# A change to a kernel

A Trainium2 kernel in Tile. Each change is traced through the code before it is run; then its result is given, and at the end why.

## The inputs

From the reference program:

~~~python
D_MODEL = 1024
BATCH = 1
SEQ = 256
DEPTH = 2
W_LRU = D_MODEL // 2
LRU_BLOCKS = 8
LRU_C = 8.0
CONV_K = 4
SSM_HEAD_DIM = 64
SSM_D_INNER = D_MODEL
SSM_HEADS = SSM_D_INNER // SSM_HEAD_DIM
SSM_GROUPS = 2
SSM_STATE = 128
SSM_CHUNK = 128
SSM_CONV_CH = SSM_D_INNER + 2 * SSM_GROUPS * SSM_STATE
ATTN_HEAD_DIM = 64
ATTN_Q_HEADS = (D_MODEL // 2) // ATTN_HEAD_DIM
ATTN_KV_HEADS = 2
WINDOW = 128
ATTN_BLOCK = WINDOW
MIX_WIDTH = W_LRU + SSM_D_INNER + ATTN_Q_HEADS * ATTN_HEAD_DIM
_SEG = (W_LRU, W_LRU,
        SSM_D_INNER, SSM_CONV_CH, SSM_HEADS,
        ATTN_Q_HEADS * ATTN_HEAD_DIM,
        ATTN_KV_HEADS * ATTN_HEAD_DIM,
        ATTN_KV_HEADS * ATTN_HEAD_DIM)
IN_COLS = sum(_SEG)
SPLIT_POINTS = tuple(int(v) for v in np.cumsum(_SEG)[:-1])
PEER_HEADS = 8
PEER_NKEYS = 128
PEER_EXPERTS = PEER_NKEYS * PEER_NKEYS
PEER_DKEY = 128
PEER_TOPK = 16
PEER_CHUNK = 128
DN_ALPHA = (2 * DEPTH) ** 0.25
DN_BETA = (8 * DEPTH) ** -0.25
LN_EPS = 1e-5
~~~

The reference program's inputs, by name, type and shape:

~~~text
x: float32 [1, 256, 1024]
emb_ln_g: float32 [1024]
emb_ln_b: float32 [1024]
w_in: float32 [2, 1024, 4368]
rg_conv_w: float32 [2, 4, 512]
rg_conv_b: float32 [2, 512]
rg_wa: float32 [2, 8, 64, 64]
rg_ba: float32 [2, 512]
rg_wx: float32 [2, 8, 64, 64]
rg_bx: float32 [2, 512]
rg_lambda: float32 [2, 512]
ssm_conv_w: float32 [2, 4, 1536]
ssm_conv_b: float32 [2, 1536]
ssm_dt_bias: float32 [2, 16]
ssm_a_log: float32 [2, 16]
ssm_d: float32 [2, 16]
ssm_norm_g: float32 [2, 1024]
attn_sinks: float32 [2, 8]
w_out: float32 [2, 2048, 1024]
ln1_g: float32 [2, 1024]
ln1_b: float32 [2, 1024]
peer_wq: float32 [2, 1024, 1024]
peer_keys: float32 [2, 2, 128, 64]
peer_u: float32 [2, 16384, 1024]
peer_v: float32 [2, 16384, 1024]
ln2_g: float32 [2, 1024]
ln2_b: float32 [2, 1024]
~~~

## The kernel

This version passes the check below. Parts that the changes do not touch are left out, as marked.

~~~python
from contextlib import ExitStack
import concourse.bass as bass
import concourse.tile as tile
from concourse import mybir
from concourse._compat import with_exitstack
F32 = mybir.dt.float32
F32R = mybir.dt.float32r
BF16 = mybir.dt.bfloat16
F16 = mybir.dt.float16
U32 = mybir.dt.uint32
AF = mybir.ActivationFunctionType
OP = mybir.AluOpType
AX = mybir.AxisListType
D = 1024
SEQ = 256
DEPTH = 2
KD = D // 128
EPS = 1e-5
ALPHA = float((2 * DEPTH) ** 0.25)
NEG = -1e30
N_XBC, N_Z, N_RGX, N_RGG, N_QKV = 12, 8, 4, 4, 6
N_IN = 1 + N_XBC + N_Z + N_RGX + N_RGG + N_QKV
N_OUT = 16
N_WQ = 8
N_W = N_IN + N_OUT + N_WQ
_PP = {}
# ... lines 27 to 31 left out
PPW = _off
_RB = {"dtb": (0, 16), "alog": (16, 16), "dsk": (32, 16), "sink": (48, 8)}
RBW = 56
R_RAW = 4
LOOK = 2
HEAD = 3
GS = float(2 ** 15)
PACE = 1.4
@with_exitstack
def trunk(ctx, tc, x, wst, ut, vr, pp_d, rb_d, lnrow, bd_d, keys_d, out):
    nc = tc.nc
    PE, ACT, DVE, POOL, SP = nc.tensor, nc.scalar, nc.vector, nc.gpsimd, nc.sync
    const = ctx.enter_context(tc.tile_pool(name="const", bufs=1))
    hpool = ctx.enter_context(tc.tile_pool(name="hpool", bufs=1))
    stream = ctx.enter_context(tc.tile_pool(name="stream", bufs=1))
    psum = ctx.enter_context(tc.tile_pool(name="psum", bufs=1, space=bass.MemoryType.PSUM))
    dram = ctx.enter_context(tc.tile_pool(name="dram", bufs=1, space=bass.MemoryType.DRAM))
    items = []
    index = {}
    def item(key, ap, kind="w"):
        index[key] = len(items)
        items.append((ap, kind))
    h_dram = []
    for l in range(DEPTH):
        hd = dram.tile([2, 128, D], F32, name=f"hd{l}")
        h_dram.append(hd)
    def row(i):
        return bass.AP(tensor=lnrow.tensor, offset=lnrow.offset + i * D, ap=[[0, 128], [1, D]])
    for l in range(DEPTH):
        for i in range(N_IN + N_OUT):
            item(("w", l, i), wst[l, i])
        item(("g1", l), row(2 + 4 * l), "r")
        item(("b1", l), row(3 + 4 * l), "r")
        for i in range(N_IN + N_OUT, N_W):
            item(("w", l, i), wst[l, i])
        for j in range(128):
            item(("u", l, j), ut[l, j])
        for j in range(128):
            item(("v", l, j), vr[l, :, j])
        for tb in range(2):
            item(("h", l, tb), h_dram[l][tb], "r")
        item(("g2", l), row(4 + 4 * l), "r")
        item(("b2", l), row(5 + 4 * l), "r")
    on_pool = set()
    for l in range(DEPTH):
        on_pool.update(index["w", l, i] for i in (0, 1, 14, 16, 18, N_IN + N_OUT, N_IN + N_OUT + 1))
        on_pool.update(index["u", l, j] for j in range(2, 52) if j % 3)
    st = dict(nd=0, ns=0)
    raws, splits, done = {}, {}, set()
    def pump_dma():
        first = 0
        while st["nd"] < len(items):
            n = st["nd"]
            if n - R_RAW >= 0 and (n - R_RAW) not in done:
                return
            raw = stream.tile([128, D], F32, name="raw", bufs=R_RAW)
            SP.dma_start(out=raw, in_=items[n][0])
            raws[n] = raw
            st["nd"] += 1
    def pump_split(upto):
        while st["ns"] <= min(upto, len(items) - 1):
            n = st["ns"]
            if items[n][1] == "w":
                pump_dma()
                if n not in raws:
                    return
                raw = raws.pop(n)
                hi = stream.tile([128, D], F32R, name="hi", bufs=LOOK + 1)
                lo = stream.tile([128, D], F32R, name="lo", bufs=LOOK + 1)
                ACT.activation(hi, raw, AF.Copy)
                (POOL if n in on_pool else DVE).tensor_tensor(lo, raw, hi.bitcast(F32), op=OP.subtract)
                splits[n] = (hi, lo)
                done.add(n)
                pump_dma()
            st["ns"] += 1
    def weights(key, ahead=True):
        n = index[key]
        pump_split(n)
        if ahead:
            pump_split(n + LOOK)
        return splits.pop(n)
    def rawtile(key):
        n = index[key]
        pump_dma()
        return raws[n]
    def rawdone(key):
        n = index[key]
        raws.pop(n)
        done.add(n)
        pump_dma()
    mixp = tc.tile_pool(name="mix0", bufs=1)
    mix = mixp.__enter__()
    jp = mix.tile([128, 128], F32, name="jp")
    POOL.iota(jp, pattern=[[1, 128]], base=0, channel_multiplier=-1, allow_small_or_imprecise_dtypes=True)
    ident = const.tile([128, 128], F32, name="ident")
    POOL.tensor_scalar(ident, jp, 0.0, None, op0=OP.is_equal)
    iota2 = const.tile([128, 128, 2], F16, name="iota2")
    iota16 = const.tile([128, 16, 16], BF16, name="iota16")
    identb = const.tile([128, 128], BF16, name="identb")
    tri_le = const.tile([128, 128], F32, name="tri_le")
    tri_gt = const.tile([128, 128], F32, name="tri_gt")
    tri_gr = const.tile([128, 128], F32R, name="tri_gr")
    mask0 = const.tile([128, 4, 128], BF16, name="mask0")
    mask1 = const.tile([128, 2, 2, 128], BF16, name="mask1")
    pp = const.tile([128, DEPTH, PPW], F32, name="pp")
    rb = const.tile([128, DEPTH, RBW], F32, name="rb")
    kbd = const.tile([128, DEPTH, 128], F32, name="kbd")
    def P(name, l, i, n=1):
        o, _ = _PP[name]
        return pp[:, l, o + i:o + i + n]
    def RB(name, l):
        o, w = _RB[name]
        return rb[:, l, o:o + w]
    def make_consts():
        POOL.iota(iota2, pattern=[[1, 128], [0, 2]], base=0, channel_multiplier=0, allow_small_or_imprecise_dtypes=True)
        POOL.iota(iota16, pattern=[[1, 16], [0, 16]], base=0, channel_multiplier=0, allow_small_or_imprecise_dtypes=True)
        POOL.tensor_scalar(identb, jp, 0.0, None, op0=OP.is_equal)
        POOL.tensor_scalar(tri_le, jp, 0.0, None, op0=OP.is_ge)
        POOL.tensor_scalar(tri_gt, jp, 0.0, None, op0=OP.is_lt)
        POOL.tensor_scalar(tri_gr, jp, 0.0, None, op0=OP.is_lt)
        for i in range(4):
            POOL.tensor_scalar(mask0[:, i, :], jp, 0.0, NEG, op0=OP.is_gt, op1=OP.mult)
        for i in range(2):
            POOL.tensor_scalar(mask1[:, i, 0, :], jp, 0.0, NEG, op0=OP.is_le, op1=OP.mult)
            POOL.tensor_scalar(mask1[:, i, 1, :], jp, 0.0, NEG, op0=OP.is_gt, op1=OP.mult)
    def load_params():
        POOL.dma_start(out=pp, in_=pp_d.rearrange("l p w -> p l w"))
        POOL.dma_start(out=rb, in_=bass.AP(tensor=rb_d.tensor, offset=rb_d.offset,
                                           ap=[[0, 128], [RBW, DEPTH], [1, RBW]]))
        for i in range(2):
            SP.dma_start(out=kbd[i * 64:(i + 1) * 64, :, :], in_=keys_d[:, i].rearrange("l d k -> d l k"))
    def mm(ps, lhsT, rhs, start, stop):
        PE.matmul(ps, lhsT, rhs, start=start, stop=stop)
    def bank(shape, name="w"):
        return psum.tile(shape, F32, name="w", bufs=4)
    def acc_bank():
        return psum.tile([128, 512], F32, name="acc", bufs=4)
    def layer_norm(h, pool, pre, gb, store, nxt=None, final=False, after=None, unit=1.0):
        ring = isinstance(gb[0], tuple)
        g, b = (rawtile(k) for k in gb) if ring else gb
        with tc.high_priority():
            hT = layer_norm_(h, pool, pre, g, b, store, nxt and index[nxt], final, after, unit)
        for k in gb if ring else ():
            rawdone(k)
        return hT
    warm = const.tile([128, 2], F32, name="warm")
    def load_sqrt(src):
        ACT.activation(warm[:, 1:2], src.bitcast(F32), AF.Sqrt, scale=0.0)
    def layer_norm_(h, pool, pre, g, b, store, nxt, final, after, unit):
        hT = None
        if not final:
            hTh = hpool.tile([128, KD, SEQ], F32R, name="hTh")
            hTl = hpool.tile([128, KD, SEQ], F32R, name="hTl")
            hT = (hTh, hTl)
        xg = pool.tile([128, 2, D], F32, name="sz")
        sq = pool.tile([128, 2, D], F32, name="xdt")
        sm = pool.tile([128, 2, 2], F32, name="ln_sm")
        mv = pool.tile([128, 2, 2], F32, name="ln_mv")
        nw = pool.tile([128, 2, 4], F32, name="ln_nw")
        stats = pool.tile([128, 2, 2, 6], F32, name="ln_st") if pre is None else None
        half = [slice(0, 512), slice(512, 1024)]
        pss = {}
        def n4(tb):
            return (nw[:, tb, i:i + 1] for i in range(4))
        def r(tb, c):
            if pre is None:
                DVE.bn_stats(stats[:, tb, c, :], h[:, tb, half[c]])
            else:
                pre(tb, c, sm[:, tb, c:c + 1])
        def mean(tb):
            if pre is None:
                DVE.bn_aggr(mv[:, tb, :], stats[:, tb].rearrange("p c s -> p (c s)"))
            else:
                DVE.tensor_scalar(mv[:, tb, 0:1], sm[:, tb, 0:1], sm[:, tb, 1:2], -1.0 / D, op0=OP.add, op1=OP.mult)
                ACT.activation(sq[:, tb, :], h[:, tb, :], AF.Square, bias=mv[:, tb, 0:1], accum_out=mv[:, tb, 1:2])
        def var(tb):
            v, s, y, t = n4(tb)
            if pre is None:
                DVE.tensor_scalar(v, mv[:, tb, 1:2], EPS, None, op0=OP.add)
            else:
                DVE.tensor_scalar(v, mv[:, tb, 1:2], 1.0 / (D * unit * unit), EPS, op0=OP.mult, op1=OP.add)
            ACT.activation(s, v, AF.Sqrt)
        def s1(tb, c):
            DVE.scalar_tensor_tensor(xg[:, tb, half[c]], h[:, tb, half[c]], mv[:, tb, 0:1], g[:, half[c]],
                                     op0=OP.subtract if pre is None else OP.add, op1=OP.mult)
        def nr(tb, i):
            v, s, y, t = n4(tb)
            if i == 0:
                DVE.reciprocal(y, s)
            elif i == 1:
                DVE.scalar_tensor_tensor(t, y, v, y, op0=OP.mult, op1=OP.mult)
            elif i == 2:
                DVE.tensor_scalar(t, t, -0.5 / unit, 1.5 / unit, op0=OP.mult, op1=OP.add)
            else:
                DVE.tensor_tensor(y, y, t, op=OP.mult)
        def s2(tb, c):
            v, s, y, t = n4(tb)
            DVE.scalar_tensor_tensor(h[:, tb, half[c]], xg[:, tb, half[c]], y, b[:, half[c]], op0=OP.mult, op1=OP.add)
            if final:
                SP.dma_start(out=store[tb][:, half[c]], in_=h[:, tb, half[c]])
                return
            ps = bank([128, 4, 128])
            for i in range(4):
                k = c * 4 + i
                PE.transpose(ps[:, i, :], h[:, tb, k * 128:(k + 1) * 128], ident)
            pss[tb, c] = ps
            ACT.activation(hTh[:, c * 4:c * 4 + 4, tb * 128:(tb + 1) * 128], ps, AF.Copy)
        def lo(tb, c):
            if not final:
                o = (slice(None), slice(c * 4, c * 4 + 4), slice(tb * 128, (tb + 1) * 128))
                DVE.tensor_tensor(hTl[o], pss[tb, c], hTh[o].bitcast(F32), op=OP.subtract)
        def p(i):
            if not final:
                pump_split(nxt + i)
        order = LN_ORDER[0 if pre is None else 2 if final else 1]
        with tc.manual_schedule(engines={DVE.engine, ACT.engine}):
            for f, *a in order:
                dict(r=r, m=mean, v=var, s=s1, n=nr, o=s2, l=lo, p=p)[f](*a)
            if after:
                after()
        if store is not None and not final:
            for tb in range(2):
                SP.dma_start(out=store[tb], in_=h[:, tb, :])
        return hT
    def seq(t):
        return [(w[0],) + tuple(int(ch) for ch in w[1:]) for w in t.split()]
    LN_ORDER = (
        seq("r00 r01 m0 v0 s00 s01 n00 r10 n01 r11 n02 m1 n03 v1 o00 o01 s10 n10 s11 n11 l00 n12 p1 n13 o10 o11 l01 l10 l11 p2"),
        seq("r00 r01 m0 s00 s01 v0 r10 n00 r11 n01 m1 n02 n03 o00 v1 o01 s10 n10 s11 n11 n12 n13 p1 o10 o11 l00 l01 l10 l11 p2"),
        seq("r00 r01 m0 s00 s01 v0 n00 n01 n02 r10 n03 r11 m1 s10 s11 v1 o00 n10 o01 n11 n12 n13 o10 o11"))
    class Background:
        def __init__(self):
            self.q = []
        def add(self, g):
            self.q.append(g)
        def step(self, n=1):
            while n and self.q:
                try:
                    next(self.q[0])
                    n -= 1
                except StopIteration:
                    self.q.pop(0)
        def drain(self):
            while self.q:
                self.step(1)
    def proj_T(w, hT, ps, first=False):
        hi, lo = w
        hTh, hTl = hT
        if first:
            for n, (a, b) in enumerate(((hi, hTh), (lo, hTh), (hi, hTl))):
                for k in range(KD):
                    mm(ps, a[:, k * 128:(k + 1) * 128], b[:, k, :], n == 0 and k == 0, n == 2 and k == KD - 1)
            return
        for k in range(KD):
            s = slice(k * 128, (k + 1) * 128)
            mm(ps, hi[:, s], hTh[:, k, :], k == 0, False)
            mm(ps, hi[:, s], hTl[:, k, :], False, False)
            mm(ps, lo[:, s], hTh[:, k, :], False, k == KD - 1)
    def newton_rsqrt(pool, v, n):
        s = pool.tile([128, n], F32, name="rs_s")
        y = pool.tile([128, n], F32, name="rs_y")
        ACT.activation(s, v, AF.Sqrt)
        DVE.reciprocal(y, s)
        DVE.tensor_tensor(s, y, y, op=OP.mult)
        DVE.tensor_tensor(s, s, v, op=OP.mult)
        DVE.tensor_scalar(s, s, -0.5, 1.5, op0=OP.mult, op1=OP.add)
        DVE.tensor_tensor(y, y, s, op=OP.mult)
        return y
    def log1p_exp_neg_abs(pool, o, xin, n, tag):
        a = pool.tile([128, n], F32, name=tag + "_a")
        e = pool.tile([128, n], F32, name=tag + "_e")
        q = pool.tile([128, n], F32, name=tag + "_q")
        ACT.activation(a, xin, AF.Abs)
        ACT.activation(e, a, AF.Exp, scale=-1.0)
        DVE.tensor_scalar(a, e, 2.0, None, op0=OP.add)
        DVE.reciprocal(a, a)
        DVE.tensor_tensor(e, e, a, op=OP.mult)
        DVE.tensor_tensor(a, e, e, op=OP.mult)
# ... lines 310 to 312 left out
        DVE.scalar_tensor_tensor(q, q, 1.0, e, op0=OP.add, op1=OP.mult)
        DVE.tensor_scalar(o, xin, 0.0, None, op0=OP.max)
        DVE.scalar_tensor_tensor(o, q, 2.0, o, op0=OP.mult, op1=OP.add)
    def layer_consts(l, mix):
        av = mix.tile([128, 16], F32, name="av")
        sp4 = mix.tile([128, 4], F32, name="sp4")
        sp8 = mix.tile([128, 4], F32, name="sp8")
        sp2 = mix.tile([128, 4], F32, name="sp2")
        hba = mix.tile([128, 8], F32, name="hba")
        lamn = mix.tile([128, 4], F32, name="lamn")
        ACT.activation(av, RB("alog", l), AF.Exp)
        DVE.tensor_scalar(lamn, P("lam", l, 0, 4), -1.0, None, op0=OP.mult)
        log1p_exp_neg_abs(mix, sp8, lamn, 4, "lm")
        DVE.tensor_scalar(sp2, sp8, 2.0, None, op0=OP.mult)
        DVE.tensor_scalar(sp4, sp8, -4.0, None, op0=OP.mult)
        DVE.tensor_scalar(hba, P("rba", l, 0, 8), 0.5, None, op0=OP.mult)
        return av, sp2, sp4, hba
    def mixer(l, mix, h, hT, pre):
        hTh, hTl = hT
        bg, bg2 = Background(), Background()
        yTh = mix.tile([128, 16, SEQ], F32R, name="yTh")
        yTl = mix.tile([128, 16, SEQ], F32R, name="yTl")
        xs = mix.tile([128, N_XBC, SEQ], F32, name="xs")
        dt = mix.tile([128, 2, 16], F32, name="dt")
        da = mix.tile([128, 2, 16], F32, name="da")
        das = mix.tile([128, 2, 2, 16], F32R, name="das")
        av, sp2, sp4, hba = pre if pre else layer_consts(l, mix)
        bda = mix.tile([128, 2, 4, 128], F32, name="bda")
        DVE.memset(bda, 0.0)
        for i in range(2):
            for hf in range(2):
                (POOL if l else SP).dma_start(out=bda[hf * 64:(hf + 1) * 64, i, :, hf * 64:(hf + 1) * 64],
                               in_=bd_d[l, i, hf].rearrange("b c d -> c b d"))
        odec = mix.tile([128, 2, 16], F32, name="odec")
        def dt_task(ps):
            dtT = mix.tile([16, SEQ], F32, name="dtT")
            ACT.activation(dtT, ps[0:16, :], AF.Copy)
            pd = bank([128, 2, 16])
            for tb in range(2):
                PE.transpose(pd[:, tb, :], dtT[:, tb * 128:(tb + 1) * 128], ident[0:16, 0:16])
            yield
            DVE.tensor_tensor(dt, pd, RB("dtb", l)[:, None, :].to_broadcast([128, 2, 16]), op=OP.add)
            dr = mix.tile([128, 2, 16], F32, name="dt_raw")
            DVE.tensor_copy(dr, dt)
            log1p_exp_neg_abs(mix, dt.rearrange("p a b -> p (a b)"), dr.rearrange("p a b -> p (a b)"), 32, "sp")
            DVE.scalar_tensor_tensor(da, dt, -1.0, av[:, None, :].to_broadcast([128, 2, 16]),
                                     op0=OP.mult, op1=OP.mult)
            ACT.activation(das[:, 0], da, AF.Copy)
            DVE.tensor_tensor(das[:, 1], da, das[:, 0].bitcast(F32), op=OP.subtract)
            yield
            yield
        def conv(o, xp, w0, bias=None):
            if bias is None:
                DVE.tensor_scalar(o, xp[:, 0:SEQ], w0(0), None, op0=OP.mult)
            else:
                DVE.tensor_scalar(o, xp[:, 0:SEQ], w0(0), bias, op0=OP.mult, op1=OP.add)
            for i in range(1, 4):
                DVE.scalar_tensor_tensor(o, xp[:, i:i + SEQ], w0(i), o, op0=OP.mult, op1=OP.add)
        pads = []
        for i in range(4):
            xp_ = mix.tile([128, SEQ + 4], F32, name=f"xp{i}")
            POOL.memset(xp_[:, 0:4], 0.0)
            pads.append(xp_[:, 1:SEQ + 4])
        def ssm_conv(blk, xp):
            conv(xs[:, blk, :], xp, lambda i: P("scw", l, blk * 4 + i))
            ACT.activation(xs[:, blk, :], xs[:, blk, :], AF.Silu, bias=P("scb", l, blk))
            yield
        y = mix.tile([128, 2, D], F32, name="y")
        xdt = mix.tile([128, 2, D], F32, name="xdt")
        cbm = mix.tile([128, 2, 2, 128], F32, name="cbm")
        bnat = mix.tile([128, 2, 128], F32, name="bnat")
        sz = mix.tile([128, 2, D], F32, name="sz")
        hd = lambda ap: ap.rearrange("p (h d) -> p h d", d=64)
        bc = lambda ap, n: ap[:, :, None].to_broadcast([128, n, 64])
        def ssm_core():
# ... lines 388 to 432 left out
            for g in range(2):
# ... lines 434 to 437 left out
                tmp = mix.tile([128, 512], F32, name="yoff")
# ... lines 439 to 441 left out
            def seg(c, q):
                srs = []
                for i in range(2):
                    sr = mix.tile([128, 4, 128], F32R, name="sr", bufs=2)
                    DVE.tensor_tensor(sr, tri_le[:, None, :].to_broadcast([128, 4, 128]),
                                      das[:, i, c, q * 4:q * 4 + 4, None].bitcast(F32).to_broadcast([128, 4, 128]),
                                      op=OP.mult)
                    srs.append(sr)
                return srs
            def dec(sr):
                ps = bank([128, 512])
                for i in range(2):
                    mm(ps, tri_gr, sr[i].rearrange("p a b -> p (a b)"), i == 0, i == 1)
                e = mix.tile([128, 4, 128], F32, name="dece", bufs=2)
                ACT.activation(e.rearrange("p a b -> p (a b)"), ps, AF.Exp)
                return e
# ... lines 458 to 481 left out
        def ssm_final():
            ss = mix.tile([128, 4], F32, name="ss")
            for tb in range(2):
                DVE.tensor_tensor(y[:, tb, :], y[:, tb, :], sz[:, tb, :], op=OP.mult)
                yield
                for g in range(2):
                    cs = slice(g * 512, (g + 1) * 512)
                    ACT.activation(sz[:, tb, cs], y[:, tb, cs], AF.Square,
                                   accum_out=ss[:, tb * 2 + g:tb * 2 + g + 1])
            yield
            DVE.tensor_scalar(ss, ss, 1.0 / 512.0, EPS, op0=OP.mult, op1=OP.add)
            r = newton_rsqrt(mix, ss, 4)
            yield
            for tb in range(2):
                for g in range(2):
                    cs = slice(g * 512, (g + 1) * 512)
                    DVE.tensor_scalar(y[:, tb, cs], y[:, tb, cs], r[:, tb * 2 + g:tb * 2 + g + 1], None, op0=OP.mult)
                yield
            for bp in range(4):
                ps = bank([128, 2, 2, 128])
                for i in range(2):
                    b = bp * 2 + i
                    for tb in range(2):
                        PE.transpose(ps[:, i, tb, :], y[:, tb, b * 128:(b + 1) * 128], ident)
                yield
                for i in range(2):
                    b = bp * 2 + i
                    src = ps[:, i].rearrange("p a b -> p (a b)")
                    ACT.activation(yTh[:, 8 + b, :], src, AF.Copy, scale=P("ng", l, b))
                    DVE.scalar_tensor_tensor(yTl[:, 8 + b, :], src, P("ng", l, b), yTh[:, 8 + b, :].bitcast(F32),
                                             op0=OP.mult, op1=OP.subtract)
                yield
        xc = mix.tile([128, 4, SEQ], F32, name="xc")
        gg = mix.tile([128, 4, SEQ], F32, name="gg")
        rr = mix.tile([128, 4, SEQ], F32, name="rr")
        ii = mix.tile([128, 4, SEQ], F32, name="ii")
        aa = mix.tile([128, 4, SEQ], F32, name="aa")
        def rg_conv(blk, xp):
            conv(xc[:, blk, :], xp, lambda i: P("rgw", l, blk * 4 + i), P("rgb", l, blk))
            yield
# ... lines 522 to 557 left out
        qT = mix.tile([128, 4, SEQ], F32, name="qT")
        kT = mix.tile([128, SEQ], F32, name="kT")
        vT = mix.tile([128, SEQ], F32, name="vT")
        vn = mix.tile([128, 2, 128], F32, name="vn")
        def attn():
# ... lines 563 to 568 left out
            small = mix.tile([128, 4, 2, 8], F32, name="at_small")
# ... lines 570 to 572 left out
            def shape(n):
                return 4 // (n + 1), 128 * (n + 1)
            def heads(ap, n, s_):
                per, _ = shape(n)
                return ap.rearrange("p (v h) -> p v h", v=2)[:, :, s_ * per:(s_ + 1) * per]
# ... lines 578 to 590 left out
            def stage_b(n, s_):
                per, w = shape(n)
                pr = mix.tile([128, 2, 512], F32, name="probs", bufs=2)
                for kv, ps in enumerate(state[n, s_]):
# ... lines 595 to 599 left out
                    for i in range(per):
                        ACT.activation(pr[:, kv, i * w:(i + 1) * w], ps[:, i, :],
                                       AF.Exp, bias=ng[:, n, h0 + i:h0 + i + 1], scale=0.125,
                                       accum_out=rs[:, n, h0 + i:h0 + i + 1])
                e = heads(es[:, n, :], n, s_)
                DVE.tensor_tensor(e, heads(sink, n, s_), heads(ng[:, n, :], n, s_), op=OP.add)
                ACT.activation(e, e, AF.Exp)
                state[n, s_] = pr
            def stage_c(n, s_):
                pr = state[n, s_]
                per, w = shape(n)
                r = heads(rs[:, n, :], n, s_)
                DVE.tensor_tensor(r, r, heads(es[:, n, :], n, s_), op=OP.add)
                DVE.reciprocal(r, r)
                prf = pr.rearrange("p v (h w) -> p v h w", w=w)
                DVE.tensor_tensor(prf, prf, r[:, :, :, None].to_broadcast([128, 2, per, w]), op=OP.mult)
            def stage_d(n, s_):
                pr = state[n, s_]
                pTs = []
                for x in range(2):
                    pt = bank([128, 4, 128])
                    for i in range(4):
                        src = pr[:, x, i * 128:(i + 1) * 128] if n == 0 else \
                            pr[:, i // 2, (i % 2) * 256 + x * 128:(i % 2) * 256 + x * 128 + 128]
                        PE.transpose(pt[:, i, :], src, ident)
                    pT = mix.tile([128, 512], F32, name="pT", bufs=2)
                    ACT.activation(pT, pt.rearrange("p a b -> p (a b)"), AF.Copy)
                    pTs.append(pT)
                state[n, s_] = pTs
            def stage_e(n, s_):
                qs = slice(n * 128, (n + 1) * 128)
                per, w = shape(n)
                pTs = state.pop((n, s_))
                po = bank([128, per, 128])
                with tc.manual_schedule(engines={PE.engine}):
                    for kk in range(n + 1):
                        for kv in range(2):
                            hs = slice(kv * 64, (kv + 1) * 64)
                            src = pTs[kv] if n == 0 else pTs[kk][:, kv * 256:(kv + 1) * 256]
                            mm(po[hs].rearrange("p a b -> p (a b)"), vn[:, kk, hs], src, kk == 0, kk == n)
                ys = slice(4 + s_ * per, 4 + (s_ + 1) * per)
                ACT.activation(yTh[:, ys, qs], po, AF.Copy)
                DVE.tensor_tensor(yTl[:, ys, qs], po, yTh[:, ys, qs].bitcast(F32), op=OP.subtract)
            for st_, u in ("a0 b0 a1 c0 b1 d0 a2 c1 e0 b2 d1 c2 e1 d2 e2").split():
                dict(a=stage_a, b=stage_b, c=stage_c, d=stage_d, e=stage_e)[st_](*units[int(u)])
                yield
        order = [8, 9, 10, 11, 0, 1, 2, 3, 4, 5, 6, 7]
        for n, blk in enumerate(order):
            ps = bank([128, SEQ])
            proj_T(weights(("w", l, n if n < 4 else n + 1)), hT, ps, n == 0)
            xp = pads[n % 4]
            ACT.activation(xp[:, 3:3 + SEQ], ps, AF.Copy)
            bg.add(ssm_conv(blk, xp))
            bg.step(1)
            if n == 3:
                ps = bank([128, SEQ])
                proj_T(weights(("w", l, 4)), hT, ps)
                dtt = dt_task(ps)
            if n == 4:
# ... lines 659 to 663 left out
        for blk in range(4):
            ps = bank([128, SEQ])
            proj_T(weights(("w", l, n0 + blk)), hT, ps)
            ACT.activation(pads[blk][:, 3:3 + SEQ], ps, AF.Copy)
            for _ in rg_conv(blk, pads[blk]):
                pass
            bg.step(RX)
        n0 += N_RGX
        for blk in range(4):
            ps = bank([128, SEQ])
            proj_T(weights(("w", l, n0 + blk)), hT, ps)
            ACT.activation(gg[:, blk, :], ps, AF.Copy)
            bg.step(RA)
        n0 += N_RGG
        bg2.add(rg_core())
        for i in range(6):
            ps = bank([128, SEQ])
            proj_T(weights(("w", l, n0 + i)), hT, ps)
            dst = qT[:, i, :] if i < 4 else (kT if i == 4 else vT)
            ACT.activation(dst, ps, AF.Copy)
            bg.step(RA)
            bg2.step(RB2)
        n0 += N_QKV
        bg2.add(attn())
        for nh in range(2):
            pz = [acc_bank() for _ in range(2)]
            for kp in range(4):
                hi, lo = weights(("w", l, n0 + nh * 4 + kp))
                for kk in range(2):
                    k = kp * 2 + kk
                    cs = slice(kk * 512, (kk + 1) * 512)
                    for tb in range(2):
                        ts = slice(tb * 128, (tb + 1) * 128)
                        mm(pz[tb], hTh[:, k, ts], hi[:, cs], k == 0, False)
                        mm(pz[tb], hTh[:, k, ts], lo[:, cs], False, False)
                        mm(pz[tb], hTl[:, k, ts], hi[:, cs], False, k == KD - 1)
                bg.step(RA)
                bg2.step(RB2)
            for tb in range(2):
                ACT.activation(sz[:, tb, nh * 512:(nh + 1) * 512], pz[tb], AF.Silu)
        n0 += N_Z
        bg.add(ssm_final())
        po = [[acc_bank() for _ in range(2)] for _ in range(2)]
        oorder = list(range(0, 16))
        def out_mm(i, kb, w, tb):
            hi, lo = w
            ts = slice(tb * 128, (tb + 1) * 128)
            for nh in range(2):
                cs = slice(nh * 512, (nh + 1) * 512)
                mm(po[tb][nh], yTh[:, kb, ts], hi[:, cs], i == 0, False)
                mm(po[tb][nh], yTh[:, kb, ts], lo[:, cs], False, False)
                mm(po[tb][nh], yTl[:, kb, ts], hi[:, cs], False, i == N_OUT - 1)
        for i, kb in enumerate(oorder):
            if i == N_OUT - HEAD:
                break
            need = {0: "rg_core", 4: "attn", 8: "ssm_final"}.get(kb)
            w = weights(("w", l, n0 + i))
            while need and any(g.__name__ == need for g in bg.q + bg2.q):
                (bg if need == "ssm_final" else bg2).step(1)
            for tb in range(2):
                out_mm(i, kb, w, tb)
            bg.step(RA)
            bg2.step(RB2)
        bg.drain()
        last = [(i, weights(("w", l, n0 + i), False)) for i in range(N_OUT - HEAD, N_OUT)]
        load_sqrt(last[0][1][0][:, 0:1])
        for tb in range(2):
            for i, w in last:
                out_mm(i, oorder[i], w, tb)
        return po
    RA, RB2, RX = 2, 2, 1
    def peer(l, pool, hT):
        hTh, hTl = hT
        act = pool.tile([128, 64, SEQ, 2], F32, name="act")
        TG = 4
        ijT = pool.tile([128, SEQ // TG, 2, TG], F16, name="ijT")
        gT = pool.tile([128, SEQ // TG, 2, TG], F16, name="gT")
        def view(slot, n):
            return act.rearrange("p a t e -> p (a t e)")[:, slot * SEQ:(slot + n) * SEQ]
        qT = view(120, 8).rearrange("p (a b) -> p a b", b=SEQ)
        for hh in range(8):
            ps = bank([128, SEQ])
            proj_T(weights(("w", l, N_IN + N_OUT + hh)), hT, ps, hh == 0)
            ACT.activation(qT[:, hh, :], ps, AF.Copy)
        scs = [view(104 + 8 * tb, 8).rearrange("p (h i k) -> p h i k", i=2, k=128) for tb in range(2)]
        for tb in range(2):
            for hq in range(2):
                ps = [bank([128, 4, 128]) for _ in range(2)]
                with tc.manual_schedule(engines={PE.engine}):
                    for hh in range(4):
                        for i in range(2):
                            hs = slice(i * 64, (i + 1) * 64)
                            mm(ps[i][:, hh, :], qT[hs, hq * 4 + hh, tb * 128:(tb + 1) * 128], kbd[hs, l, :],
                               True, True)
                for i in range(2):
                    ACT.activation(scs[tb][:, hq * 4:hq * 4 + 4, i, :], ps[i], AF.Copy)
        def top16(vals, idx, src):
            DVE.max(vals[:, 0:8], src)
            DVE.max_index(idx[:, 0:8], vals[:, 0:8], src)
            DVE.match_replace(src, vals[:, 0:8], src, -3e38)
            DVE.max(vals[:, 8:16], src)
            DVE.max_index(idx[:, 8:16], vals[:, 8:16], src)
        def routing(tb, stage):
# ... lines 767 to 777 left out
            fp = view(base + 6, 1)[:, 0:128]
            sm = view(base + 6, 1)[:, 128:144]
            ex = view(base + 7, 1)[:, 0:128].rearrange("p (h k) -> p h k", k=16)
            gr = view(base + 7, 1)[:, 128:256]
# ... lines 782 to 791 left out
            if stage == 2:
                yield from select(tb, tf, pab, bs, bp, px, py, fx, fy, fp, sm, ex, gr, oh, tx)
                return
            DVE.tensor_copy(tf, ti)
# ... lines 796 to 802 left out
            for hh in range(8):
                top16(bs[:, hh, :], bp[:, hh * 16:hh * 16 + 16], cand[:, hh, :])
                yield
        def select(tb, tf, pab, bs, bp, px, py, fx, fy, fp, sm, ex, gr, oh, tx):
            DVE.tensor_tensor(ex, bs, bs[:, :, 0:1].to_broadcast([128, 8, 16]), op=OP.subtract)
            yield
            ACT.activation(ex, ex, AF.Exp)
# ... lines 810 to 814 left out
            yield
            DVE.scalar_tensor_tensor(fx, fy, 12.0, fx, op0=OP.subtract, op1=OP.max)
            DVE.tensor_scalar(fy, fx, 4.0, 48.0, op0=OP.mult, op1=OP.add)
            DVE.scalar_tensor_tensor(fy, fx, 16.0, fy, op0=OP.mult, op1=OP.min)
            DVE.tensor_copy(pab[:, 0, :], fx)
            DVE.tensor_tensor(pab[:, 1, :], fp, fy, op=OP.subtract)
            DVE.tensor_reduce(sm[:, 0:8], ex, axis=AX.X, op=OP.add)
            DVE.reciprocal(sm[:, 8:16], sm[:, 0:8])
            DVE.tensor_tensor(ex, ex, sm[:, 8:16, None].to_broadcast([128, 8, 16]), op=OP.mult)
            yield
            gs = slice(tb * 128 // TG, (tb + 1) * 128 // TG)
            grp = lambda ap: ap.rearrange("p (g t) -> p g t", t=TG)
            for i in range(2):
                ACT.activation(tx, tf[:, :, i, :, None].to_broadcast([128, 8, 16, 16]).rearrange("p h a k -> p a h k"),
                               AF.Copy)
                DVE.tensor_tensor(oh.rearrange("p a (h k) -> p a h k", k=16),
                                  pab[:, i, None, :].to_broadcast([128, 16, 128]).rearrange("p a (h k) -> p a h k", k=16),
                                  iota16[:, :, None, :].to_broadcast([128, 16, 8, 16]), op=OP.is_equal)
                yield
                DVE.tensor_tensor(oh, oh, tx.rearrange("p a h k -> p a (h k)"), op=OP.mult)
# ... lines 835 to 849 left out
        def gates(t0):
            g = t0 // TG
            eq = pool.tile([128, 2, TG // 2, 128, 2], F16, name="eq", bufs=2)
            A = pool.tile([128, 2, TG // 2, 128, 2], F16, name="ga", bufs=2)
            sh = [128, TG, 128, 2]
            def pairs(ap):
                return ap.rearrange("p c (a e) -> p (c a) e", e=2)[:, :, None, :].to_broadcast(sh)
            DVE.tensor_tensor(eq.rearrange("p c a k e -> p (c a) k e"), iota2[:, None, :, :].to_broadcast(sh),
                              pairs(ijT[:, g]), op=OP.is_equal)
            DVE.tensor_tensor(A.rearrange("p c a k e -> p c (a k) e"),
                              eq[:, 0].rearrange("p a k e -> p (a k) e")[:, None].to_broadcast([128, 2, TG * 64, 2]),
                              pairs(gT[:, g]), op=OP.mult)
            return A, eq
        def wmm(A, eq):
            ps = bank([128, TG, 128])
            for i in range(TG):
                for c in range(2):
                    mm(ps[:, i, :], A[:, c, i // 2, :, i % 2], eq[:, 1, i // 2, :, i % 2], c == 0, c == 1)
            return ps
        def apply(t0, ps):
            c = state["c"]
            v = act[:, :, t0:t0 + TG, :].rearrange("p a t e -> p t a e")
            g = ps.rearrange("p t (a e) -> p t a e", e=2)
            c //= 2
            if c > 0:
                DVE.tensor_tensor(v[:, :, 0:c], v[:, :, 0:c], g[:, :, 0:c], op=OP.mult)
            if c < 64:
                ACT.activation(v[:, :, c:64], g[:, :, c:64], AF.Copy)
            state["t"] = t0 + TG
        def wgen():
            prev = {}
            ng = SEQ // TG
            for i in range(ng + 2):
                if i < ng:
                    prev[i] = gates(i * TG)
                if 0 <= i - 1 < ng:
                    prev[i - 1] = wmm(*prev[i - 1])
                if i >= 2:
                    apply((i - 2) * TG, prev.pop(i - 2))
                state["n"] = i + 1
                yield
        def uevac(jp_, ps):
            j = jp_ * 2
            a = act[:, jp_].rearrange("p t e -> p e t")
            t = state["t"]
            if t > 0:
                ACT.activation(ps[:, :, 0:t], ps[:, :, 0:t], AF.Gelu)
                DVE.tensor_tensor(a[:, :, 0:t], a[:, :, 0:t], ps[:, :, 0:t], op=OP.mult)
            if t < SEQ:
                ACT.activation(a[:, :, t:SEQ], ps[:, :, t:SEQ], AF.Gelu)
            state["c"] = j + 2
        def route():
# ... lines 902 to 905 left out
            for _ in routing(1, 0):
                more = next(choice, 0) is None
                yield 1.5 if more else 1.0
            for _ in choice:
                yield 0.5
# ... lines 911 to 920 left out
        for jp_ in range(64):
            ps = psum.tile([128, 2, SEQ], F32, name="acc", bufs=4)
            for i in range(2):
                j = jp_ * 2 + i
                proj_T(weights(("u", l, j)), hT, ps[:, i, :])
                if steps:
                    credit += PACE
                    while steps and credit > 0:
                        w = next(steps, None)
                        if w is None:
                            steps, credit = None, 0.0
                            order.__exit__(None, None, None)
                        else:
                            credit -= w
                else:
                    credit += min(1.0, (SEQ // TG + 3 - state["n"]) / (128 - j))
                    if credit >= 1:
# ... lines 938 to 940 left out
        bg.drain()
        po = [[acc_bank() for _ in range(2)] for _ in range(2)]
        early = [[pool.tile([128, w], F32R, name=nm, bufs=2) for _ in range(2)]
                 for nm, w in (("eq", 512), ("ga", 512))]
        ring = []
        def gslot(jp_):
            if jp_ < 2:
                return early[jp_]
            if not ring:
                ring.extend(hpool.tile([128, 4, 2 * SEQ], F32R, name=nm) for nm in ("hTh", "hTl"))
            return [r[:, jp_ % 4, :] for r in ring]
        def gsplit(jp_):
            gh, gl = gslot(jp_)
            gh, gl = (g.rearrange("p (e t) -> p e t", e=2) for g in (gh, gl))
            src = act[:, jp_].rearrange("p t e -> p e t")
            ACT.activation(gh, src, AF.Copy)
            DVE.tensor_tensor(gl, src, gh.bitcast(F32), op=OP.subtract)
        for jp_ in range(2):
            gsplit(jp_)
        def v_mm(j, w, tb):
            hi, lo = w
            o = (j % 2) * SEQ + tb * 128
            a, b = (g[:, o:o + 128] for g in gslot(j // 2))
            for nh in range(2):
                cs = slice(nh * 512, (nh + 1) * 512)
                mm(po[tb][nh], a, hi[:, cs], j == 0, False)
                mm(po[tb][nh], a, lo[:, cs], False, False)
                mm(po[tb][nh], b, hi[:, cs], False, j == 127)
        for j in range(128 - HEAD):
            if j % 2 == 0 and j // 2 + 2 < 64:
                gsplit(j // 2 + 2)
            w = weights(("v", l, j))
            for tb in range(2):
                v_mm(j, w, tb)
        last = [(j, weights(("v", l, j), False)) for j in range(128 - HEAD, 128)]
        load_sqrt(last[0][1][0][:, 0:1])
        for tb in range(2):
            for j, w in last:
                v_mm(j, w, tb)
        return po
    h = mix.tile([128, 2, D], F32, name="h")
    gb = mix.tile([128, 2, D], F32, name="y")
    for i in range(2):
        SP.dma_start(out=h[:, i, :], in_=x[i * 128:(i + 1) * 128, :])
        SP.dma_start(out=gb[:, i, :], in_=row(i))
    pump_dma()
    load_params()
    consts = []
    hT = layer_norm(h, mix, None, (gb[:, 0, :], gb[:, 1, :]), None, ("w", 0, 0),
                    after=lambda: consts.append(layer_consts(0, mix)))
    make_consts()
    for l in range(DEPTH):
        po = mixer(l, mix, h, hT, consts.pop() if consts else None)
        def resid(tb, nh, acc, po=po, h=h):
            cs = slice(nh * 512, (nh + 1) * 512)
            DVE.scalar_tensor_tensor(h[:, tb, cs], h[:, tb, cs], ALPHA, po[tb][nh], op0=OP.mult, op1=OP.add,
                                     accum_out=acc)
        hT = layer_norm(h, mix, resid, (("g1", l), ("b1", l)), h_dram[l], ("w", l, N_IN + N_OUT))
        mixp.__exit__(None, None, None)
        with tc.tile_pool(name=f"peer{l}", bufs=1) as pool:
            po = peer(l, pool, hT)
        mixp = tc.tile_pool(name=f"mix{l + 1}", bufs=1)
        mix = mixp.__enter__()
        h = mix.tile([128, 2, D], F32, name="h")
        def resid2(tb, nh, acc, po=po, h=h, l=l):
            cs = slice(nh * 512, (nh + 1) * 512)
            DVE.scalar_tensor_tensor(h[:, tb, cs], rawtile(("h", l, tb))[:, cs], ALPHA * GS, po[tb][nh],
                                     op0=OP.mult, op1=OP.add, accum_out=acc)
            if nh:
                rawdone(("h", l, tb))
        last = l == DEPTH - 1
        outs = [out[tb * 128:(tb + 1) * 128, :] for tb in range(2)]
        hT = layer_norm(h, mix, resid2, (("g2", l), ("b2", l)), outs if last else None,
                        None if last else ("w", l + 1, 0), final=last, unit=GS)
    mixp.__exit__(None, None, None)
def _layout(inp):
    import numpy as np
    L = DEPTH
# ... lines 1019 to 1026 left out
    def blocks(a):
        n = a.shape[2] // 128
        return a.reshape(L, KD, 128, n, 128).transpose(0, 3, 2, 1, 4).reshape(L, n, 128, D)
    def headperm(a, axis):
        s = list(a.shape)
        v = a.reshape(s[:axis] + [2, 4, 64] + s[axis + 1:])
        return np.swapaxes(v, axis, axis + 1).reshape(s)
# ... lines 1034 to 1044 left out
    def chan(a):
        a = np.asarray(a)
        return a.reshape(L, a.shape[1] // 128, 128).transpose(0, 2, 1)
    def taps(a):
        a = np.asarray(a)
        n = a.shape[2] // 128
        return a.reshape(L, 4, n, 128).transpose(0, 3, 2, 1).reshape(L, 128, 4 * n)
# ... lines 1052 to 1056 left out
    for l in range(L):
        rows += [np.asarray(inp[n])[l] for n in ("ln1_g", "ln1_b", "ln2_g", "ln2_b")]
    lnrow = np.stack(rows)
    bd = np.stack([np.asarray(inp["rg_wa"]), np.asarray(inp["rg_wx"])], 1)
    bd = bd.reshape(L, 2, 4, 2, 64, 64).transpose(0, 1, 3, 2, 4, 5)
    keys = np.asarray(inp["peer_keys"]).transpose(0, 1, 3, 2)
    return {"x": c(np.asarray(inp["x"])[0]), "wst": c(wst), "ut": c(ut), "vr": c(vr),
            "pp": c(pp), "rb": c(rbv), "lnrow": c(lnrow), "bd": c(bd), "keys": c(keys)}
def kernel(**inputs):
    import concourse.bacc as _bacc
# ... lines 1067 to 1069 left out
    for name, a in _layout(inputs).items():
        arrays[f"in_{name}"] = a
        args.append(nc.dram_tensor(f"in_{name}", a.shape, mybir.dt.from_np(a.dtype), kind="ExternalInput").ap())
    args.append(nc.dram_tensor("out", (SEQ, D), F32, kind="ExternalOutput").ap())
# ... lines 1074 to 1078 left out
~~~

## The check

Each version is built for the chip and then run in the instruction-level simulator with its race detector on. The run must end, and the outputs must be finite and agree with the reference within bounds. A version can fail by a data race, a semaphore race, a deadlock, NaN or inf, wrong values, a read of memory that it has not written, or a refusal by the build. The simulator fills memory that was never written with NaN and refuses most reads of bytes that still belong to an earlier tile. Tile gives a tile its slot at its first write; tiles of one tag take their slots in the order in which the code first writes them, while other ready work may be reordered; a deadlock over slots is found when the kernel is built. The race detector takes semaphore waits and drains, with what follows from them, as order. Queue order serves between TensorE's matmuls and transposes, except in the row-tile case below; on another engine it does not order a compute instruction's write after an earlier compute instruction's read, whatever the distance. It also counts as data races, when nothing orders them, two engines on one PSUM bank and 32-partition quadrant, reads included; two matmuls from different row tiles of one tiling mode into one bank and quadrant; and two Pool instructions in which different Q7 cores both read or both write the same 16 partitions, the cores being counted from each operand's start partition. A wait on an engine's compute instruction covers its earlier compute instructions. Most reads of SBUF or PSUM bytes last written under another tensor's name are refused, padding included.

## Change 1, to the kernel above

~~~diff
--- before.py
+++ after.py
@@ -74,7 +74,7 @@
         item(("b2", l), row(5 + 4 * l), "r")
     on_pool = set()
     for l in range(DEPTH):
-        on_pool.update(index["w", l, i] for i in (0, 1, 14, 16, 18, N_IN + N_OUT, N_IN + N_OUT + 1))
+        on_pool.update(index["w", l, i] for i in (14, 16, 18))
         on_pool.update(index["u", l, j] for j in range(2, 52) if j % 3)
     st = dict(nd=0, ns=0)
     raws, splits, done = {}, {}, set()
@@ -183,6 +183,8 @@
             hTh = hpool.tile([128, KD, SEQ], F32R, name="hTh")
             hTl = hpool.tile([128, KD, SEQ], F32R, name="hTl")
             hT = (hTh, hTl)
+        row = lambda t, c: t[c] if isinstance(t, list) else t[:, half[c]]
+        plain = lambda tb: pre is None and tb == 0
         xg = pool.tile([128, 2, D], F32, name="sz")
         sq = pool.tile([128, 2, D], F32, name="xdt")
         sm = pool.tile([128, 2, 2], F32, name="ln_sm")
@@ -194,26 +196,28 @@
         def n4(tb):
             return (nw[:, tb, i:i + 1] for i in range(4))
         def r(tb, c):
-            if pre is None:
+            if plain(tb):
                 DVE.bn_stats(stats[:, tb, c, :], h[:, tb, half[c]])
+            elif pre is None:
+                ACT.activation(sq[:, tb, half[c]], h[:, tb, half[c]], AF.Copy, accum_out=sm[:, tb, c:c + 1])
             else:
                 pre(tb, c, sm[:, tb, c:c + 1])
         def mean(tb):
-            if pre is None:
+            if plain(tb):
                 DVE.bn_aggr(mv[:, tb, :], stats[:, tb].rearrange("p c s -> p (c s)"))
             else:
                 DVE.tensor_scalar(mv[:, tb, 0:1], sm[:, tb, 0:1], sm[:, tb, 1:2], -1.0 / D, op0=OP.add, op1=OP.mult)
                 ACT.activation(sq[:, tb, :], h[:, tb, :], AF.Square, bias=mv[:, tb, 0:1], accum_out=mv[:, tb, 1:2])
         def var(tb):
             v, s, y, t = n4(tb)
-            if pre is None:
+            if plain(tb):
                 DVE.tensor_scalar(v, mv[:, tb, 1:2], EPS, None, op0=OP.add)
             else:
                 DVE.tensor_scalar(v, mv[:, tb, 1:2], 1.0 / (D * unit * unit), EPS, op0=OP.mult, op1=OP.add)
             ACT.activation(s, v, AF.Sqrt)
         def s1(tb, c):
-            DVE.scalar_tensor_tensor(xg[:, tb, half[c]], h[:, tb, half[c]], mv[:, tb, 0:1], g[:, half[c]],
-                                     op0=OP.subtract if pre is None else OP.add, op1=OP.mult)
+            DVE.scalar_tensor_tensor(xg[:, tb, half[c]], h[:, tb, half[c]], mv[:, tb, 0:1], row(g, c),
+                                     op0=OP.subtract if plain(tb) else OP.add, op1=OP.mult)
         def nr(tb, i):
             v, s, y, t = n4(tb)
             if i == 0:
@@ -226,7 +230,7 @@
                 DVE.tensor_tensor(y, y, t, op=OP.mult)
         def s2(tb, c):
             v, s, y, t = n4(tb)
-            DVE.scalar_tensor_tensor(h[:, tb, half[c]], xg[:, tb, half[c]], y, b[:, half[c]], op0=OP.mult, op1=OP.add)
+            DVE.scalar_tensor_tensor(h[:, tb, half[c]], xg[:, tb, half[c]], y, row(b, c), op0=OP.mult, op1=OP.add)
             if final:
                 SP.dma_start(out=store[tb][:, half[c]], in_=h[:, tb, half[c]])
                 return
@@ -243,10 +247,13 @@
         def p(i):
             if not final:
                 pump_split(nxt + i)
+        def keep(tb, n):
+            for _ in range(n):
+                mm(bank([128, 256]), ident, h[:, tb, 768:1024], True, True)
         order = LN_ORDER[0 if pre is None else 2 if final else 1]
         with tc.manual_schedule(engines={DVE.engine, ACT.engine}):
             for f, *a in order:
-                dict(r=r, m=mean, v=var, s=s1, n=nr, o=s2, l=lo, p=p)[f](*a)
+                dict(r=r, m=mean, v=var, s=s1, n=nr, o=s2, l=lo, p=p, k=keep)[f](*a)
             if after:
                 after()
         if store is not None and not final:
@@ -256,9 +263,9 @@
     def seq(t):
         return [(w[0],) + tuple(int(ch) for ch in w[1:]) for w in t.split()]
     LN_ORDER = (
-        seq("r00 r01 m0 v0 s00 s01 n00 r10 n01 r11 n02 m1 n03 v1 o00 o01 s10 n10 s11 n11 l00 n12 p1 n13 o10 o11 l01 l10 l11 p2"),
-        seq("r00 r01 m0 s00 s01 v0 r10 n00 r11 n01 m1 n02 n03 o00 v1 o01 s10 n10 s11 n11 n12 n13 p1 o10 o11 l00 l01 l10 l11 p2"),
-        seq("r00 r01 m0 s00 s01 v0 n00 n01 n02 r10 n03 r11 m1 s10 s11 v1 o00 n10 o01 n11 n12 n13 o10 o11"))
+        seq("r00 r01 r10 r11 m0 v0 s00 s01 m1 n00 n01 n02 n03 o00 v1 o01 s10 s11 n10 n11 n12 n13 o10 o11 p0 l00 l01 l10 l11 p1 p2"),
+        seq("r00 r01 m0 s00 s01 v0 r10 n00 n01 n02 n03 o00 o01 k05 r11 m1 s10 s11 v1 l00 n10 n11 n12 n13 o10 o11 p0 l01 l10 l11 p1 p2"),
+        seq("r00 r01 m0 s00 s01 v0 r10 n00 n01 n02 n03 o00 o01 r11 m1 s10 s11 v1 n10 n11 n12 n13 o10 o11"))
     class Background:
         def __init__(self):
             self.q = []
@@ -705,10 +712,10 @@
         bg.add(ssm_final())
         po = [[acc_bank() for _ in range(2)] for _ in range(2)]
         oorder = list(range(0, 16))
-        def out_mm(i, kb, w, tb):
+        def out_mm(i, kb, w, tb, nhs=(0, 1)):
             hi, lo = w
             ts = slice(tb * 128, (tb + 1) * 128)
-            for nh in range(2):
+            for nh in nhs:
                 cs = slice(nh * 512, (nh + 1) * 512)
                 mm(po[tb][nh], yTh[:, kb, ts], hi[:, cs], i == 0, False)
                 mm(po[tb][nh], yTh[:, kb, ts], lo[:, cs], False, False)
@@ -728,8 +735,9 @@
         last = [(i, weights(("w", l, n0 + i), False)) for i in range(N_OUT - HEAD, N_OUT)]
         load_sqrt(last[0][1][0][:, 0:1])
         for tb in range(2):
-            for i, w in last:
-                out_mm(i, oorder[i], w, tb)
+            for nh in range(2):
+                for i, w in last:
+                    out_mm(i, oorder[i], w, tb, (nh,))
         return po
     RA, RB2, RX = 2, 2, 1
     def peer(l, pool, hT):
@@ -957,11 +965,11 @@
             DVE.tensor_tensor(gl, src, gh.bitcast(F32), op=OP.subtract)
         for jp_ in range(2):
             gsplit(jp_)
-        def v_mm(j, w, tb):
+        def v_mm(j, w, tb, nhs=(0, 1)):
             hi, lo = w
             o = (j % 2) * SEQ + tb * 128
             a, b = (g[:, o:o + 128] for g in gslot(j // 2))
-            for nh in range(2):
+            for nh in nhs:
                 cs = slice(nh * 512, (nh + 1) * 512)
                 mm(po[tb][nh], a, hi[:, cs], j == 0, False)
                 mm(po[tb][nh], a, lo[:, cs], False, False)
@@ -975,18 +983,26 @@
         last = [(j, weights(("v", l, j), False)) for j in range(128 - HEAD, 128)]
         load_sqrt(last[0][1][0][:, 0:1])
         for tb in range(2):
-            for j, w in last:
-                v_mm(j, w, tb)
+            for nh in range(2):
+                for j, w in last:
+                    v_mm(j, w, tb, (nh,))
         return po
     h = mix.tile([128, 2, D], F32, name="h")
     gb = mix.tile([128, 2, D], F32, name="y")
+    SP.dma_start(out=gb[0:1], in_=lnrow[None, 0:2, :])
     for i in range(2):
         SP.dma_start(out=h[:, i, :], in_=x[i * 128:(i + 1) * 128, :])
-        SP.dma_start(out=gb[:, i, :], in_=row(i))
     pump_dma()
+    one = const.tile([1, 128], F32, name="one")
+    DVE.memset(one, 1.0)
+    gain_bias = []
+    for i in range(2):
+        gain_bias.append([acc_bank() for _ in range(2)])
+        for c in range(2):
+            mm(gain_bias[i][c], one, gb[0:1, i, c * 512:(c + 1) * 512], True, True)
     load_params()
     consts = []
-    hT = layer_norm(h, mix, None, (gb[:, 0, :], gb[:, 1, :]), None, ("w", 0, 0),
+    hT = layer_norm(h, mix, None, gain_bias, None, ("w", 0, 0),
                     after=lambda: consts.append(layer_consts(0, mix)))
     make_consts()
     for l in range(DEPTH):
~~~

### Trace

1. Hunks in order.
- `on_pool`: splits of w 0, 1 and two WQ blocks move from Pool to DVE (tag `lo`).
- `row`, `plain`: local lambdas in `layer_norm_`.
- `r`, `mean`, `var`, `s1`: the first norm's tb=1 takes ACT sums, writing `sq` (tag `xdt`), `sm`, `mv`.
- `s1`, `s2`: gain and bias come through `row`, possibly from PSUM.
- `keep`: dummy matmuls into tag `w`.
- `LN_ORDER`: three new orders.
- `out_mm`, `v_mm`: the last three blocks run nh-outer.
- Start: gain and bias go to partition 0 of `gb`, then by K=1 matmuls with `one` into four `acc` banks.

2. `on_pool`. The choice is only `(POOL if n in on_pool else DVE).tensor_tensor(lo, raw, hi.bitcast(F32), ...)`. Operands are SBUF and legal on DVE. The new fact is that, inside the norm, this subtract sits in DVE's manual order; step 7 uses that.

3. Lambdas. `row` is local to `layer_norm_`, so `row(2 + 4 * l)` in the item list still calls the outer one. `half` is bound later than the lambda but before any call. `plain(tb)` is true only for the first norm at tb=0.

4. Statistics at tb=1 of the first norm. `r10` and `r11` write sums of 512 into `sm[:,1,0:1]` and `sm[:,1,1:2]` by `accum_out`. `mean(1)` gives (a+b)·(-1/1024) = -mean. Square with that bias accumulates Σ(h-mean)² into `mv[:,1,1:2]`. `var` multiplies by 1/(1024·1) and adds EPS. `s1` then uses `OP.add`, since `plain(1)` is false, giving h-mean. At tb=0, `bn_aggr` fills mean and variance, and `OP.subtract` is used.
Is any cell read unwritten? `sm[:,0]` and `stats[:,1]` are neither written nor read in this norm. Later norms have `plain` false for both tb, as `pre is None` was false before. Does `sq` meet stale data? It is only written here, and the mixer's `xdt` is another tile of that tag, waiting for its release.

5. Gain source. `SP.dma_start(out=gb[0:1], in_=lnrow[None, 0:2, :])` has shapes [1,2,1024] on both sides; rows 0 and 1 are what `row(0)` and `row(1)` addressed. The matmul has lhsT `one` [1,128], rhs `gb[0:1, i, c*512:...]` [1,512] and output [128,512] F32, exactly one 2 KiB bank. The 127 other partitions of `gb` stay unwritten; does anything read them? The only readers are these matmuls, on partition 0. `one` is set by `DVE.memset(one, 1.0)` before use. The product with 1.0 gives each row on all 128 partitions.
Type test: `ring = isinstance(gb[0], tuple)` sees a list, so it is false; `g, b = gb` unpacks two lists, and `row(g, c)` returns tile c. For ring gains, a raw tile is sliced as before.

6. PSUM legality and banks. `s1` and `s2` now have h or `xg` in SBUF, a pointer scalar in SBUF and one PSUM tensor. The Trainium skill's PSUM page limits a VectorE instruction to one PSUM tensor input, pointer scalars not counted; this fits. Four `acc` tiles fill the 4 bufs; with `w` that is 8 banks. The next `acc` users come in the mixer and need the norm's DVE readers to finish; the norm needs nothing of those users. Each gain bank has one start=True matmul, so no group is cleared, and Tile makes DVE's reads wait for PE. The K=1 matmuls go to separate banks, so row tiles do not share one.
Space: `one` adds 512 bytes per partition to `const`. The printed peer tiles are act 128 KiB, raw 16, hi/lo 24, hTh/hTl 16, eq/ga 8, ijT/gT 2: 194 KiB. Printed constants add about 6.5 KiB plus `pp`, whose width is partly hidden. Against about 208 KiB this leaves several KiB; the mixer total cannot be formed because `ssm_core`, `rg_core` and `attn` are partly left out. The growth is small.

7. Order 0: `... o00 v1 o01 s10 s11 n10..n13 o10 o11 p0 l00 l01 l10 l11 p1 p2`. Four transposed `w` banks are live until their `l`. Is there a fifth needed before `l00`? `p0` takes only SBUF tiles, and 4 bufs hold all four. DVE's `p0` subtract waits for ACT's copy, after the `o11` evacuation; that needs only transposes and h. `l00` follows. The dependencies run forward. Each order also has m after both r, v after m, n after v, o after n03 or n13 and both s.

8. Order 1 with `k05`. Live `w` banks after `o01`: two, held until `l00` and `l01`. `keep(0,5)` allocates five [128,256] F32 tiles (1 KiB each), written by one matmul each and read by nobody. k1 and k2 take the two other slots. k3: does it have to wait for `o00`'s slot? Slots come from a free pool, and k1 is released by its only accessor, the matmul; k3 can take that slot, k4 and k5 likewise.
Then `l00` frees one before `o10`, and `o10`, `o11` need two: o01+o10+o11 is three of four. `l01` is after `p0`, but `p0` needs no bank. Under strict rotation, k4 would wait for `l01`, behind ACT's `o10`; the free-pool allocation closes that cycle.
`keep` reads `ident` and `h[:, 0, 768:1024]`; `o01` writes columns 512 to 1023 before it. K=128 on both sides, legal shapes.

9. Pump in order 1. With g1 at G, b1 at G+1 and WQ from G+2: G+2 needs G-2 done, G+3 needs G-1 done, both mixer weights already split. `p0` and `p1` get them. `p2` wants G+4, needing G done, so `if n not in raws: return`. At a layer's end with h0 at X: g2 and b2 need v126 and v127; w0 at X+4 needs `rawdone` of h0, traced in `r01`; w1 needs `r11`. Both precede `p0`. The three `hi` slots held by `last` free with the last matmuls, which await nothing of the norm.

10. nh-outer loops. For tb=0, nh=0, i runs 13, 14, 15; then nh=1; then tb=1. Each bank still gets i=0 with start first and i=15 with stop last. DVE can read `po[0][0]` while PE writes `po[0][1]`: other bank. `r10` before `o00` waits for `po[1][0]`, which depends on no norm result. Order-1 evacuation into `hTh` waits for the peer's ring tile of that name, read until tb=1, nh=1; those matmuls wait only on weights and `gsplit`.

11. Order 2 contains every r, m, v, s, n and o with no banks or pumps; `s2` writes h, then stores. The h dependencies are Tile's.

12. Weighing: the riskiest new access is the five unread `keep` banks in tag `w` between `o01` and `l01`. Release after the sole matmul, with slots from the free pool, closes it. Next is the PSUM gain operand, closed by one PSUM tensor per instruction. No fault was reached; the forecast is that the version passes, with slot behaviour and unseen space the remaining doubt.

Verdict before the run: it passes the check (chance of passing: 85 in 100).

### Result

The version passed the check. It also gave the right result on a Trainium2 chip.

## Why change 1 passed

A near version produced NaN or inf:

~~~text
NonfiniteError: h_91 has 131 nan elements, 0.19989013671875%
~~~

From that version to this one (the hunks that bear on the fault; 9 others are left out):

~~~diff
--- before.py
+++ after.py
@@ -246,5 +250,5 @@
         def keep(tb, n):
             for _ in range(n):
-                mm(bank([128, 512]), identb, h[:, tb, 768:1024].bitcast(BF16), True, True)
+                mm(bank([128, 256]), ident, h[:, tb, 768:1024], True, True)
         order = LN_ORDER[0 if pre is None else 2 if final else 1]
         with tc.manual_schedule(engines={DVE.engine, ACT.engine}):
~~~

`keep` adds five matmuls whose results nobody reads, so it is easy to take their operands as harmless. The place that could break is the moving operand. This version passes `ident` and `h[:, tb, 768:1024]` as F32: 256 finite values per partition, the ones `o01` has just normalised.

The near version passed `h[:, tb, 768:1024].bitcast(BF16)`. Each F32 value then becomes two bf16 values, and one of them is only its low 16 bits. Those bits are close to arbitrary, so about 1 in 256 has an all-ones exponent, which is nearly always a NaN.

The message fits this by count. 131 elements at 0.19989013671875% means 65536 elements, which is 128 × 512, exactly the size of the bf16 view. Of these, 32768 are low halves, and 32768 / 256 = 128, close to 131. The message names `h_91`; that it is the tile `h` read in `keep` is likely, since it names no instruction.

The rule that refuses a non-finite operand comes from the check and its message. On a chip the NaN products would stay in banks that no instruction reads and that the next start=True write replaces, so harm there is unlikely; the near version on a chip is not run.

The trace in hindsight. The forecast was right, but no step asked whether the values that `keep` reads are finite; step 8 came nearest, with "reads `ident` and `h[:, 0, 768:1024]`" and a check of order and shape.
Step 11 is worded too broadly: "no banks or pumps" holds only for new `w` banks and `p` entries. In order 2, `r` calls `resid2`, which reads the four `po[tb][nh]` acc banks, and its `rawdone` calls `pump_dma`. The verdict does not change.
Step 12 put the main risk on the slots of the `keep` banks; the near run points at the operand's dtype view instead.
The pass settles the doubts about slots and space for this build. Step 6's space total rested on left-out lines, among them the width of `pp`.

To carry over. When a change adds matmuls whose results are unread, check that their operands are finite in the dtype they are read as: F32 data viewed as BF16 yields NaN from its low halves, and this check stops on it.
